# A change to a kernel

A Trainium2 kernel in raw Bass. Each change is traced through the code before it is run; then its result is given, and at the end why.

## The inputs

From the reference program:

~~~python
D_MODEL = 1024
BATCH = 1
SEQ = 128
DEPTH = 2
DEC_BATCH = 1
DEC_SEQ = 256
PAST_LEN = 128
GRID_W = 64
N_EVEN = (DEPTH + 1) // 2
N_ODD = DEPTH // 2
RMS_EPS = 1e-6
NEG_INF = -1e30
SSD_INNER = D_MODEL
SSD_HEADDIM = 64
SSD_HEADS = SSD_INNER // SSD_HEADDIM
SSD_GROUPS = 2
SSD_STATE = 128
SSD_CONV = 5
SSD_CHUNK = 128
SSD_XBC = SSD_INNER + 2 * SSD_GROUPS * SSD_STATE
HY_CH = D_MODEL
HY_ORDER = 2
HY_SHORT = 3
HY_BANDS = 16
HY_FEAT = 1 + 2 * HY_BANDS
HY_HID = 64
HY_MIN_DECAY = abs(math.log(1e-2) / 1.5)
HY_MAX_DECAY = abs(math.log(1e-2) / 0.3)
EVEN_IN = SSD_INNER + SSD_XBC + SSD_HEADS + 3 * HY_CH
EVEN_OUT = SSD_INNER + HY_CH
HEAD_DIM = 64
NA_HEADS = D_MODEL // 128
NA_WIDTH = NA_HEADS * HEAD_DIM
NA_WIN_R = 8
NA_WIN_C = 16
NA_QCB = 16
NA_KCB = NA_QCB + NA_WIN_C
MLA_HEADS = D_MODEL // 128
MLA_Q_RANK = D_MODEL // 4
MLA_KV_RANK = D_MODEL // 8
MLA_NOPE = 64
MLA_ROPE = 32
MLA_V = 64
MLA_QK = MLA_NOPE + MLA_ROPE
ROPE_FREQS = MLA_ROPE // 4
MOE_GROUPS = 4
~~~

The reference program's inputs, by name, type and shape:

~~~text
x_prompt: float32 [1, 128, 1024]
x_sample: float32 [1, 256, 1024]
state_ssd: float32 [1, 1, 2, 16, 64, 128]
cache_na_k: float32 [1, 1, 8, 128, 64]
cache_na_v: float32 [1, 1, 8, 128, 64]
cache_mla_ckv: float32 [1, 1, 128, 128]
cache_mla_krope: float32 [1, 1, 128, 32]
c: float32 [1, 1024]
c_ctx: float32 [1024]
w_ada: float32 [2, 1024, 6144]
b_ada: float32 [2, 6144]
norm_mix: float32 [2, 1024]
norm_ffn: float32 [2, 1024]
norm_final: float32 [1024]
ev_w_in: float32 [1, 1024, 5648]
ev_conv_w: float32 [1, 5, 1536]
ev_conv_b: float32 [1, 1536]
ssd_A_log: float32 [1, 2, 16]
ssd_dt_bias: float32 [1, 2, 16]
ssd_d: float32 [1, 16]
ssd_norm: float32 [1, 1024]
hy_conv_w: float32 [1, 3, 3072]
hy_conv_b: float32 [1, 3072]
hy_w1: float32 [1, 33, 64]
hy_b1: float32 [1, 64]
hy_w2: float32 [1, 64, 64]
hy_b2: float32 [1, 64]
hy_w3: float32 [1, 64, 4096]
hy_freq: float32 [1, 2, 64]
hy_bias: float32 [1, 2, 1024]
ev_w_out: float32 [1, 2048, 1024]
od_w_in: float32 [1, 1024, 1952]
mla_q_norm: float32 [1, 256]
mla_w_uq: float32 [1, 256, 768]
mla_kv_norm: float32 [1, 128]
mla_w_ukv: float32 [1, 128, 1024]
na_rel_bias: float32 [1, 8, 15, 31]
od_w_out: float32 [1, 1024, 1024]
moe_w_gr: float32 [2, 1024, 4]
moe_b_gr: float32 [2, 4]
moe_w_er: float32 [2, 1024, 32]
moe_b_er: float32 [2, 32]
moe_w_gate: float32 [2, 32, 1024, 256]
moe_w_up: float32 [2, 32, 1024, 256]
moe_w_down: float32 [2, 32, 256, 1024]
~~~

## The kernel

This version passes the check below. Parts that the changes do not touch are left out, as marked.

~~~python
from contextlib import ExitStack
import math
import numpy as np
import concourse.bass as bass
from concourse import mybir
F32 = mybir.dt.float32
I32 = mybir.dt.int32
BF16 = mybir.dt.bfloat16
ALU = mybir.AluOpType
ACT = mybir.ActivationFunctionType
AX_X = mybir.AxisListType.X
P = 128
D = 1024
KD = D // P
LP, LS = 128, 256
T = LP + LS
# ... lines 17 to 19 left out
HEADS, HDIM, STATE, GROUPS = 16, 64, 128, 2
# ... lines 21 to 24 left out
HY_TAPS, HY_HID, HY_FEAT, HY_BANDS = 3, 64, 33, 16
COL_XBC, COL_DT, COL_HY = D, D + XBC, D + XBC + HEADS
AH, AD = 8, 64
GRID_W, WIN_R, WIN_C = 64, 8, 16
ROPE = 32
QK = AD + ROPE
QR = 256
E, PERG, NG, HID = 32, 8, 4, 256
CAP = 64
# ... lines 34 to 41 left out
ROUNDS = T // CAP
BIG = 1e30
SLOT, NSLOT = 4096, 6
# ... lines 45 to 51 left out
    for kind in [("xbc",)] * 3 + [("z",)] * 2 + [("hy", q) for q in range(3) for _ in range(2)]:
# ... lines 53 to 74 left out
TURNS = [(kind, i, g) for kind in ("na", "ml") for g in range(AH // 2) for i in ("p", 0, 1)]
# ... lines 76 to 85 left out
def bank_plan():
# ... lines 87 to 98 left out
    def scaled(which, t, early="", own=(None, None)):
# ... lines 100 to 172 left out
        for t, bank in ((0, 6), (2, 7)):
# ... lines 174 to 231 left out
    def spread(l):
        job(("pick", l), "act", None, 7)
# ... lines 234 to 248 left out
    for c in range(8):
        job(("qk", c), "act", ("od", c // 4) if c % 4 == 3 else None)
# ... lines 251 to 266 left out
    for n in range(2):
        for a in range(2):
            job(("score", n, a), "act", None, 2 * n + a)
    for t in range(NT):
        job(("v", t), "act", ("od", 2) if t == 2 else None, (6, 7, 4)[t])
    for n in range(len(TURNS) + 1):
        if n + 2 < len(TURNS):
            for a in range(2):
                job(("score", n + 2, a), "act", None, (n + 2) % 2 * 2 + a)
        if n >= len(TURNS) - 1:
            job(("odout", 0, n - len(TURNS) + 1), "dve", None, n - len(TURNS) + 1)
        if n >= 1:
            job(("mixed", n - 1), "act", None, 6 + (n - 1) % 2)
# ... lines 280 to 298 left out
    at, held, banks, prior = 7, {}, [], []
    for i, (_, _, _, bank) in enumerate(PLAN):
# ... lines 301 to 310 left out
LAST_SCORES_NA = ("score", len(TURNS) // 2 - 1, 1)
LAST_MIXED = ("mixed", len(TURNS) - 1)
# ... lines 313 to 323 left out
assert max(NROWS) <= P
C_ID, C_LT, C_ONE, C_GT, C_LE, C_GE = (i * P for i in range(6))
NCST = 6 * P
def host_constants():
# ... lines 328 to 334 stand in the diff
        f = a[:, None] * (a[None, :] + 0.5) * th
        parts = [np.cos(f), -np.sin(f), np.cos(f).T / n, -np.sin(f).T / n]
        return np.stack([x.reshape(n // P, P, n).transpose(1, 0, 2).reshape(P, -1) for x in parts], 1)
    def halves(n):
        h = n // 2
        i = np.arange(h)
        even, odd = 2 * i, n - 1 - 2 * i
        a = np.arange(n, dtype=np.float64)[:, None]
        f = a * (even + 0.5) * math.pi / n
        filt = [np.cos(f)[0::2], np.cos(f)[1::2], -np.sin(f)[0::2], -np.sin(f)[1::2]]
        both = [(np.cos(x) + np.sin(x), np.cos(x) - np.sin(x))
# ... lines 346 to 348 left out
        return np.concatenate(filt + to + back, 1)
    dft_all = np.concatenate([dft(LP).reshape(P, -1), halves(LS)], 1).astype(np.float32)
    by_parity = np.concatenate([np.arange(0, LS, 2), np.arange(1, LS, 2)])
    def times(n):
        return np.linspace(0.0, 1.0, n)
    def feat(n):
        t = times(n)[:, None]
        w = 2.0 * math.pi * np.arange(n) / n
        bands = np.linspace(1e-4, HY_BANDS - 1, HY_BANDS)
        ang = w[:, None] * bands[None]
        return np.concatenate([t, np.cos(ang), -np.sin(ang)], -1).T
    feats = np.concatenate([feat(LP), feat(LS)[:, by_parity]], 1).astype(np.float32)
    deltas = np.linspace(abs(math.log(1e-2) / 1.5), abs(math.log(1e-2) / 0.3), D)
    t = np.concatenate([times(LP), times(LS)[by_parity]])
    decay = np.exp(-t[:, None] * deltas).astype(np.float32).reshape(NT, P, D)
    q = np.arange(LS) % GRID_W
    c0 = np.clip(q - WIN_C // 2, 0, GRID_W - WIN_C)
    ok = (q[None, :] >= c0[:, None]) & (q[None, :] < c0[:, None] + WIN_C)
    mask = np.where(ok, 0.0, -BIG).astype(np.float32).reshape(2, P, LS)[:, ::-1]
    nf = ROPE // 4
    inv = 10000.0 ** (-np.arange(nf) / nf)
    pos = np.stack([np.arange(LS) // GRID_W, np.arange(LS) % GRID_W])
    ang = pos[:, None, :] * inv[None, :, None]
    rope = np.stack([np.stack([np.cos(ang), np.cos(ang)], 1), np.stack([-np.sin(ang), np.sin(ang)], 1)])
    rope = np.tile(rope.reshape(2, ROPE, LS).transpose(1, 0, 2), (P // ROPE, 1, 1)).astype(np.float32)
    place = np.arange(CAP)
    spread = place % 8 * 8 + (place // 8 + place % 8) % 8
    slots = np.empty(T)
    for r in range(ROUNDS):
        slots[r * CAP + spread] = r * CAP + place
    slots = np.tile(slots, (P, 1)).astype(np.float32)
    entry = np.stack(np.broadcast_arrays((np.arange(NT) * P - 4096)[None, None, :], i[:, None, None] + 1, (np.arange(2) * T)[None, :, None]), -1)
    small = np.concatenate([np.tile(np.arange(ROUNDS) * CAP, (P, 1)), entry.reshape(P, -1), np.tile(8 - np.arange(8), (P, 1)),
                            np.where(i < HY_HID, 1, -1)[:, None]], 1).astype(np.float32)
# ... lines 383 to 389 stand in the diff
        sems = {}
        def S(name):
            if name not in sems:
                sems[name] = ctx.enter_context(nc.semaphore(name))
            return sems[name]
        def sb(name, shape, dt=F32):
            return ctx.enter_context(nc.sbuf_tensor(name, shape, dt))
        ring = sb("ring", [P, NSLOT * SLOT])
        xR = sb("xR", [P, NT, D])
# ... lines 399 to 406 left out
        small = sb("small", [P, ROUNDS + 6 * NT + PERG + 2 + NT])
        sgn, eps = small[:, -5:-4], small[:, -4:-3]
        counti = sb("counti", [P, 1], I32)
        ar = sb("arena", [P, 19744])
        psum = ctx.enter_context(nc.psum_tensor("bank", [P, 8, 512], F32))
        banks = [psum[:, i, :] for i in range(8)]
        gates_d = nc.dram_tensor("gates", (2, 2, 2, D), F32).ap()
        rows_d = [nc.dram_tensor("rows%d" % l, (T, D), F32).ap() for l in range(2)]
        outs_d = [nc.dram_tensor("expert_rows%d" % l, (2 * T, D), F32).ap() for l in range(2)]
        ident = cst[:, C_ID:C_ID + P]
        after, upto = cst[:, C_GT:C_GT + P], cst[:, C_LE:C_LE + P]
        before, since = cst[:, C_LT:C_LT + P], cst[:, C_GE:C_GE + P]
        ones = cst[:, C_ONE:C_ONE + P]
        def area(at, *shape):
            n = int(np.prod(shape))
            assert at + n <= 19744, (at, shape)
            v = ar[:, at:at + n]
            if len(shape) == 2:
                v = v.rearrange("p (a b) -> p a b", a=shape[0])
            if len(shape) == 3:
                v = v.rearrange("p (a b c) -> p a b c", a=shape[0], b=shape[1])
            return v
# ... lines 429 to 432 left out
        pick = scr[:, 512:536]
        ada_rows = rstdw[:, :]
        xn = {w: area(at, NT, D) for w, at in (("mix0", 8192), ("ffn0", 0), ("mix1", 14336), ("ffn1", 0))}
        unread = rstdw[:, 2 * P:4 * P].bitcast(BF16)
        nsum = scr[:, 618:624].rearrange("p (t h) -> p t h", t=NT)
        nrs = small[:, -3:]
        spare = scr[:, 511:512]
        gstage = area(14336, 2, 512)
        grows = (area(18432, D), area(2 * D, D))
# ... lines 442 to 444 left out
        xtok = area(7680, NT, D)
# ... lines 446 to 457 left out
        sent = area(15616, 4, D)
# ... lines 459 to 503 left out
        qT = area(0, 4, T)
        kT = area(1536, 4, 4 * P)
# ... lines 506 to 510 left out
        rope = area(8192, 2, LS)
# ... lines 512 to 517 left out
        vm = area(16384, 4, 512)
        ckto = area(18432, P)
        krto = area(18560, ROPE)
        ckctok = area(18592, P)
# ... lines 522 to 528 stand in the diff
        wqr = mla[:, 1024:1536].rearrange("p (k n) -> p k n", k=2)
        wk, wv = mla[:, 1536:2048], mla[:, 2048:2560]
        sqq = mla[:, 2560:3328].rearrange("p (k n) -> p k n", k=2)
        sqkv, rkv = mla[:, 3328:3712], mla[:, 3712:4096]
        nbias = ring[:, 4 * SLOT:5 * SLOT].rearrange("p (i h n) -> p i h n", i=2, h=AH)
# ... lines 534 to 536 left out
        qrot = heads_at[:, 0:2 * LS].rearrange("p (r n) -> p r n", r=2)
        oT = hT
# ... lines 539 to 541 left out
        ob, xsT, hidT = area(0, D), area(D, D), area(18528, HID)
        htok = area(3072, NT, D)
        onehots = [area(at, NT, T // 2).bitcast(BF16) for at in (18880, D)]
        rmask = area(18816, NT * E // 2).bitcast(BF16)
        rtok = area(18528, 3 * NT * E).bitcast(BF16).rearrange("p (c t e x) -> p c t e x", c=2, t=NT, x=3)
        rsc = area(0, D)
        ahead = [area(6144 + SLOT * i, SLOT) for i in range(3)]
        yg = [area(6144 + 2048 * t, 2, D) for t in range(NT)]
        gff_row, gfin_row = area(12288, 2, D)[0:1, :, :], area(2048, D)[0:1, :]
# ... lines 551 to 555 left out
        thr, entry = small[:, 0:ROUNDS], small[:, ROUNDS:ROUNDS + 6 * NT].rearrange("p (a x) -> p a x", x=3)
        tie = small[:, ROUNDS + 6 * NT:ROUNDS + 6 * NT + PERG]
# ... lines 558 to 575 left out
        def backwards(ap):
            step, n = ap.ap[-1]
            return bass.AP(ap.tensor, ap.offset + step * (n - 1), [*ap.ap[:-1], [-step, n]])
        done = S("pe_done")
        taken = {x: S(x + "_took") for x in ("act", "dve", "rows", "turn")}
        def full(eng, *name):
            eng.wait_ge(done, JOB[name] + 1)
        def took(eng, *name):
            i = JOB[name]
            if TAKER[i] == "none" and name[0] == "U":
                i += 1
            if TAKER[i] == "weighed":
                eng.wait_ge(S("weighed"), 2 * NT * name[1] + 4 * name[2] + name[3] + 1)
            elif TAKER[i] == "summed":
                eng.wait_ge(S("weighed"), 2 * NT * name[1] + 2 * name[2] + name[3] + 1)
            elif TAKER[i] in ("act_chunks", "dve_chunks"):
                chunk_taken(eng, TAKER[i][:3], int(name[1][-1]), 3)
            elif TAKER[i] == "first":
                first_taken(eng, name[3], 3)
            elif TAKER[i] != "none":
                eng.wait_ge(taken[TAKER[i]], RANK[i])
# ... lines 597 to 601 left out
        def bank(*name):
            return banks[BANK[JOB[name]]]
# ... lines 604 to 612 left out
        def block_source(b):
# ... lines 614 to 619 left out
            if b[0] == "hy":
                c0 = COL_HY + b[1] * D + b[2] * 512
# ... lines 622 to 648 left out
        def _(sp):
            for t in range(NT):
                src = A["x_prompt"][0] if t == 0 else A["x_sample"][0, (t - 1) * P:t * P, :]
                sp.dma_start(xR[:, t, :], src).then_inc(S("x_in"), 16)
            def static_load(k, first_after_experts):
                s = k % NSLOT
                if k == len(FIRST) - 1:
                    sp.wait_ge(done, JOB[LAST_SPEC_S] + 1)
                elif k == SSD_NEXT:
                    sp.wait_ge(done, JOB[("y", NT - 1, 3)] + 1)
                elif k >= NSLOT and not first_after_experts:
                    sp.wait_ge(done, LAST_USE[LOADS[k - NSLOT]] + 1)
                sp.dma_start(block_view(LOADS[k]), block_source(LOADS[k])).then_inc(S("full%d" % s), 16)
# ... lines 662 to 665 left out
            def halves(dst):
                return dst.rearrange("p (e m) -> p e m", e=2)
            def ahead_load(l, part):
                if l == 0:
                    sp.wait_ge(done, JOB[LAST_UTK if part == 0 else LAST_INV] + 1)
                else:
                    sp.wait_ge(done, JOB[LAST_MIXED] + 1)
                    sp.wait_ge(S("cache_out"), 64)
                sp.dma_start(halves(ahead[part]), expert_source(l, AHEAD, part)).then_inc(expert_sem(l, 2, part), 16)
            def first_load(l, m, part):
                s = 3 * m + part
                last = max(k for k in range(len(FIRST) if l == 0 else len(LOADS)) if k % NSLOT == s)
                if l == 0 and s == HY_SLOTS[0]:
                    sp.wait_ge(done, JOB[LAST_SPEC_S] + 1)
                elif l == 0 and s == HY_LENT:
                    sp.wait_ge(done, JOB[LAST_INV] + 1)
                elif l == 1 and s >= 3:
                    sp.wait_ge(done, JOB[(("vm", 3), LAST_SCORES_NA, LAST_MIXED)[s - 3]] + 1)
                elif LAST_USE[LOADS[last]] is None:
                    sp.wait_ge(S("wout_used"), LOADS[last][1] + 1)
                else:
                    sp.wait_ge(done, LAST_USE[LOADS[last]] + 1)
                sp.dma_start(halves(expert_place(m, part)), expert_source(l, m, part)).then_inc(expert_sem(l, m, part), 16)
            def late_load(l):
                sp.wait_ge(S("gather%d_0" % l), 16)
                sp.dma_start(halves(late), expert_source(l, 3, 0)).then_inc(expert_sem(l, 3, 0), 16)
            def next_load(l, used, n, b, pair, part):
                place = place_of(n, part, b)
                sp.wait_ge(S(("g_done%d", "gu_done%d", "down_done%d")[part] % l), used + 1)
                sp.dma_start(halves(expert_place(place, part)), expert_source(l, pair, part)).then_inc(expert_sem(l, place, part), 16)
            def expert_loads(l):
# ... lines 697 to 721 left out
                r = trips(sp, l)
                with sp.Fori(4, r - 2) as i:
# ... lines 724 to 732 left out
                sp.wait_ge(S("down_done%d" % l), len(PLACES[2]))
                sp.dma_start(halves(expert_place(2, 2)), expert_source(l, PAIRS - 2, 2)).then_inc(expert_sem(l, 2, 2), 16)
# ... lines 735 to 737 left out
            def row_loads(l, r):
                even, odd = sp.to_reg(16 * r), sp.to_reg(16 * r - 16)
                sp.wait_ge(S("stored%d_0" % l), even)
                sp.wait_ge(S("stored%d_1" % l), odd)
                src = outs_d[l].rearrange("(c t p) n -> t p c n", c=2, p=P)
                for h in range(2):
                    sp.dma_start(yg[0][:, :, wide(h)], src[0][:, :, wide(h)]).then_inc(S("yg0%d" % h), 16)
                for t in range(1, NT):
                    sp.dma_start(yg[t], src[t]).then_inc(S("yg%d" % t), 16)
            n1 = len(FIRST)
            first_k = LOAD_AT[("xbc", 0)]
            for k in range(n1 - 1):
                if k == first_k:
                    sp.dma_start(block_view(LOADS[k])[:, 0:4, :], block_source(LOADS[k])[:, 0:4, :]).then_inc(S("first_x_in"), 16)
                else:
                    static_load(k, False)
                if k + 1 == SSD_NEXT:
                    for l in range(2):
                        for c in range(2):
                            sp.dma_start(outs_d[l][c * T:(c + 1) * T, :], K["k_zero"]).then_inc(S("blank"), 16)
                if k == LOAD_AT[("ada", 0, 3)]:
                    sp.dma_start(block_view(("xbc", 0))[:, 4:8, :], block_source(("xbc", 0))[:, 4:8, :])\
# ... lines 760 to 762 left out
            for k in range(n1, len(LOADS)):
                s = k % NSLOT
                gone = 2 * r - (1 if s < 3 else 0)
                sp.wait_ge(S("down_done0") if s % 3 == 2 else S("gu_done0"), gone)
# ... lines 767 to 770 left out
        def _(pe):
# ... lines 772 to 779 left out
            def mm(out, lhsT, rhs, start, stop_):
                return nc.tensor.matmul(out, lhsT, rhs, start=start, stop=stop_, skip_group_check=True)
# ... lines 782 to 1010 left out
            def outputs(step, t, q):
# ... lines 1012 to 1015 left out
                for pair in range(2):
                    for term in range(2 if t else 1):
                        for side in range(2):
                            j = 2 * pair + side
                            o = ps[side * HDIM:(side + 1) * HDIM, pair * P:(pair + 1) * P]
                            hp = slice((4 * q + j) * HDIM, (4 * q + j + 1) * HDIM)
# ... lines 1022 to 1233 left out
            def moe(l):
# ... lines 1235 to 1344 left out
                ps = open_bank("pick", l)
# ... lines 1346 to 1360 left out
                took(pe, "pick", l)
# ... lines 1362 to 1404 left out
            for c in range(8):
                if c % 4 == 0:
                    arrived(("od", c // 4))
                project(("qk", c), block_view(("od", c // 4)), c % 4 * P, hT)
# ... lines 1409 to 1415 stand in the diff
                    ps = open_bank("ss", "kv")
                    pe.wait_ge(S("sq"), sq_base("kv") + 1)
                    mm(ps[:, 0:T], ones, sqkv, True, True).then_inc(done, 1)
            ps = open_bank("mctx")
# ... lines 1420 to 1444 left out
            ps = open_bank("ktok")
            took(pe, "qk", 7)
            for c in range(4):
# ... lines 1448 to 1454 stand in the diff
            def scores(n):
                kind, i, g = TURNS[n]
                q0 = 0 if i == "p" else LP + i * P
                ps = [open_bank("score", n, a) for a in range(2)]
                if kind == "na":
                    if n == 0:
                        took(pe, "kctx")
                    nk = P if i == "p" else LS + P
# ... lines 1463 to 1476 stand in the diff
                keys, nk = (slice(0, P), P) if i == "p" else (slice(P, 4 * P), 3 * P)
                for a in range(2):
                    hp = slice(a * AD, (a + 1) * AD)
                    mm(ps[a][:, 0:nk], qnT[hp, g, q0:q0 + P], knT[hp, g, keys], True, False)
                for a in range(2):
                    r, j = divmod(2 * g + a, P // ROPE)
                    rp = slice(j * ROPE, (j + 1) * ROPE)
                    nc.tensor.matmul(ps[a][:, 0:nk], qrT[rp, r, q0:q0 + P], krT[rp, keys], start=False, stop=True,
                                     tile_position=(j * ROPE, 0), skip_group_check=True).then_inc(done, 1)
            def turned(n):
                nk = 1 if TURNS[n][1] == "p" else 3
                pe.wait_ge(S("prob"), n + 1)
                for a in range(2):
                    ps = open_bank("turned", n, a)
                    for j in range(nk):
                        last = tr(ps[:, j * P:(j + 1) * P], prob[n % 3][:, a, j * P:(j + 1) * P])
                    last.then_inc(done, 1)
            def mixed(n):
                kind, i, g = TURNS[n]
                nk = 1 if i == "p" else 3
                ps = open_bank("mixed", n)
                for a in range(2):
                    took(pe, "turned", n, a)
                for j in range(nk):
                    for a in range(2):
                        hv = slice((2 * g + a) * AD, (2 * g + a + 1) * AD)
                        if kind == "na":
# ... lines 1504 to 1506 left out
                        last = mm(ps[a * AD:(a + 1) * AD, 0:P], v, probT[n % 2][:, a, j * P:(j + 1) * P], j == 0, j == nk - 1)
# ... lines 1508 to 1517 left out
            for n in range(len(TURNS) + 1):
# ... lines 1519 to 1524 left out
                if n >= 1:
                    mixed(n - 1)
# ... lines 1527 to 1532 left out
        def _(act):
            A_ = nc.scalar.activation
            def take_cst():
                act.dma_start(cst[:, :], K["k_cst"]).then_inc(S("cst_in"), 16)
            for i, tile in enumerate(ROWS):
                at = 0
                for name, n in tile:
# ... lines 1540 to 1542 left out
                    elif len(src.shape) == 2:
# ... lines 1544 to 1550 left out
            def root(which, width):
                full(act, "ss", which)
                A_(rstd, bank("ss", which)[:, 0:T], ACT.Sqrt, bias=eps[:, 0:1], scale=1.0 / width).then_inc(taken["act"], 1)
            squared = [0]
            def squares(t, h):
                A_(unread, xR[:, t, wide(h)], ACT.Square, scale=D ** -0.5, accum_out=nsum[:, t, h:h + 1]).then_inc(S("xsq"), 1)
# ... lines 1557 to 1564 left out
            def scale(which, t):
                act.wait_ge(S("xrs"), NT * NORMS.index(which) + t + 1)
                A_(xn[which][:, t, 0:512], xR[:, t, 0:512], ACT.Copy, scale=nrs[:, t:t + 1]).then_inc(S("xn0"), 1)
# ... lines 1568 to 1580 left out
            def ada(l, b0):
                if (l, b0 + 1) in ADA_ENDS:
# ... lines 1583 to 1585 left out
                    A_(ada_rows, bank("adaw", l, b0 + 1)[:, :], ACT.Copy).then_inc(taken["act"], 1)
# ... lines 1587 to 1621 left out
            for c in range(KX + 1):
                if c < KX:
# ... lines 1624 to 1628 left out
                    A_(cpad[:, c % 2, 2 * PAD + LP:2 * PAD + T], ps[:, LP:T], ACT.Copy).then_inc(taken["act"], 1)
                    ada_after("xbc", c)
                if c:
                    act.wait_ge(S("conv"), c)
                    A_(xbcT[:, c - 1, 0:LP], cacc[:, (c - 1) % 2, 0:LP], ACT.Silu)
                    A_(xbcT[:, c - 1, LP:T], cacc[:, (c - 1) % 2, LP + PAD:T + PAD], ACT.Silu).then_inc(S("xbc"), 1)
# ... lines 1635 to 1695 left out
            def pad_chunk(c):
# ... lines 1697 to 1699 left out
                A_(hpad[:, c % 2, 2 + LP:2 + T], ps[:, LP:T], ACT.Copy).then_inc(taken["act"], 1)
# ... lines 1701 to 1710 left out
            for c in range(3 * KD):
# ... lines 1712 to 1714 left out
                if ("hy", c // KD, c % KD) in F_AFTER:
                    i = F_AFTER[("hy", c // KD, c % KD)]
                    act.wait_ge(S("farg"), i + 1)
                    dst = h1[0:HY_HID, :] if i == 0 else hsP
                    src = farg[0:HY_HID, :] if i == 0 else farg
                    A_(dst, src, ACT.Sin).then_inc(S("fsin"), 1)
# ... lines 1721 to 1753 left out
            def moe(l):
                which, name = "ffn%d" % l, ("wout", "odout")[l]
                for t in range(NT):
# ... lines 1757 to 1763 left out
                    scale(which, t)
# ... lines 1765 to 1810 left out
                for t in range(1, NT):
                    A_(diag0[:, t, :], ident, ACT.Copy, scale=ysw[:, t:t + 1])
                full(act, "pick", l)
                A_(pick_slot, bank("pick", l)[:, 0:T].rearrange("p (t n) -> p t n", t=NT), ACT.Copy).then_inc(taken["act"], 1)
# ... lines 1815 to 1817 left out
                for h in range(2):
                    act.wait_ge(S("yg0%d" % h), 16 * (l + 1))
                    A_(yg[0][:, 0, wide(h)], yg[0][:, 0, wide(h)], ACT.Copy, scale=ysw[:, 0:1]).then_inc(S("first_choice"), 1)
# ... lines 1821 to 1828 left out
                if l == 0:
                    scale("mix1", 0)
                measure(1)
                if l == 0:
                    take_scaled("mix1", 0)
                    scale("mix1", 1)
                    measure(2)
                    scale("mix1", 2)
# ... lines 1837 to 1845 left out
            A_(krsum, bank("kr")[:, 0:T], ACT.Copy).then_inc(taken["act"], 1)
            took(act, "lat", 2)
            for k in range(2):
                A_(sqq[:, k, :], latT[:, k, :], ACT.Square).then_inc(S("sq"), 1)
# ... lines 1850 to 1857 stand in the diff
                if c == 2:
                    root("q", QR)
                    full(act, "ss", "kv")
                    A_(rkv, bank("ss", "kv")[:, 0:T], ACT.Sqrt, bias=eps[:, 0:1], scale=1.0 / P).then_inc(taken["act"], 1)
# ... lines 1862 to 1883 left out
            full(act, "kctx")
            A_(kT[:, :, T:T + P], bank("kctx")[:, :].rearrange("p (c n) -> p c n", c=4), ACT.Copy).then_inc(taken["act"], 1)
            took(act, "kctx")
            act.dma_start(outs[3][0, 0].rearrange("h t c -> t h c"), ktok.rearrange("p (h c) -> p h c", h=AH)).then_inc(S("cache_out"), 16)
# ... lines 1888 to 1894 stand in the diff
                for a in range(2):
                    A_(prob[b][:, a, 0:w], bank("score", n, a)[:, 0:w], ACT.Exp, bias=nrows[:, b, 1, a:a + 1], scale=scale,
                       accum_out=nrows[:, b, 2, a:a + 1]).then_inc(taken["act"], 1)
            def take_turned(n):
                w = (1 if TURNS[n][1] == "p" else 3) * P
                full(act, "turned", n, 0)
                if n >= 2:
                    full(act, "mixed", n - 2)
                A_(probT[n % 2][:, 0, 0:w], bank("turned", n, 0)[:, 0:w], ACT.Copy).then_inc(taken["turn"], 1)
            def take_mixed(n):
# ... lines 1905 to 1911 stand in the diff
                full(act, "v", t)
                A_(vtok[:, t, :], bank("v", t)[:, :], ACT.Copy).then_inc(taken["act"], 1)
            took(act, "v", 0)
            act.dma_start(outs[4][0, 0].rearrange("h t c -> t h c"), vtok[:, 0, :].rearrange("p (h c) -> p h c", h=AH)).then_inc(S("cache_out"), 16)
# ... lines 1916 to 1923 left out
            for t in range(NT):
                dst = outs[0][0] if t == 0 else outs[1][0, (t - 1) * P:t * P, :]
                for h in range(2):
                    act.wait_ge(S("fin%d" % t), h + 1)
                    act.dma_start(dst[:, wide(h)], xR[:, t, wide(h)]).then_inc(S("y_out"), 16)
# ... lines 1929 to 1931 left out
        def _(dve):
            TT, TS, STT = nc.vector.tensor_tensor, nc.vector.tensor_scalar, nc.vector.scalar_tensor_tensor
            COPY, RED = nc.vector.tensor_copy, nc.vector.tensor_reduce
            link = Chain(dve, "dve_chain")
            mult, add, sub = ALU.mult, ALU.add, ALU.subtract
            def col(name, i):
# ... lines 1938 to 1944 left out
            def ada(l, b0):
                if (l, b0 + 1) in ADA_ENDS:
                    first = ADA_ENDS[(l, b0 + 1)]
                    n = b0 + 2 - first
                    full(dve, "ada", l, b0 + 1)
                    bias = par[:, PAR["b_ada"] + l * 48 + 4 * first:PAR["b_ada"] + l * 48 + 4 * (first + n)]
                    sums = bank("ada", l, b0 + 1)[:, 0:8 * n].rearrange("p (m b v) -> p b m v", m=4, b=n)
# ... lines 1952 to 1963 left out
            def root(which, t):
# ... lines 1965 to 1968 left out
                if which != "final":
                    TS(xn[which][:, t, 512:D], xR[:, t, 512:D], nrs[:, t:t + 1], None, mult).then_inc(S("xn1"), 1)
# ... lines 1971 to 2059 left out
            def enter_state(d):
                dst = (1, 2)[d]
# ... lines 2062 to 2077 left out
            def state_terms(t, d):
# ... lines 2079 to 2082 left out
                for g in range(2):
# ... lines 2084 to 2086 left out
                    dst = ps if d else yoffs[t - 1][g]
# ... lines 2088 to 2125 left out
            def norm_product(k):
                STT(out=szT[:, k, :], in0=szT[:, k, :], scalar=col("ssd_norm", k), in1=rstd, op0=mult, op1=mult).then_inc(S("yn"), 1)
# ... lines 2128 to 2145 left out
            for c in range(3 * KD):
# ... lines 2147 to 2149 left out
                dst = (u0T, p1T, hyT)[q][:, k, :]
# ... lines 2151 to 2220 left out
            def prompt_gate(b, o):
                full(dve, "inv", b, o, 0, 0)
                dst = (p1T if o == 0 else hyT)[:, 4 * b:4 * b + 4, cols(0)]
                take(TT(dst, dst, by_chunk(bank("inv", b, o, 0, 0)[:, :]), mult))
            def sample_gate(b, o):
# ... lines 2226 to 2228 left out
                dst = (p1T if o == 0 else hyT)[:, 4 * b:4 * b + 4, :]
# ... lines 2230 to 2259 left out
            def moe(l):
# ... lines 2261 to 2325 left out
                link(RED(cm, cmp_[:, 1:ROUNDS], AX_X, add))
                COPY(counti[:, :], cm).then_inc(S("trips%d" % l), 1)
                tb, sf = rsc[:, 780:876], rsc[:, 876:972]
                def table(name, first, n):
# ... lines 2330 to 2332 left out
                    link(RED(tb[:, cs], ts[:, :, 0:2], AX_X, add))
# ... lines 2334 to 2338 left out
                link(RED(gs_, rsc_g.rearrange("p (t g) -> p t g", t=NT), AX_X, add))
# ... lines 2340 to 2365 left out
                for t in range(NT):
                    for e in range(2):
                        for c, dst in enumerate((pick_tok, pick_slot)):
                            i = NT * c + t
                            last = TS(dst[:, t, e * CAP:(e + 1) * CAP], slotrow[:, 0:CAP], last_pos[:, i:i + 1], last_w[:, 2 * i + e:2 * i + e + 1],
# ... lines 2371 to 2415 left out
                    take_scaled("mix1", 2)
                else:
                    combine(2, 1)
                    root("final", 1)
# ... lines 2420 to 2432 stand in the diff
                for a in range(2):
                    took(dve, "score", n, a)
                link(nc.vector.reciprocal(nrows[:, b, 3, :], nrows[:, b, 2, :]))
                for a in range(2):
                    last = TS(prob[b][:, a, 0:w], prob[b][:, a, 0:w], nrows[:, b, 3, a:a + 1], None, mult)
                last.then_inc(S("prob"), 1)
            def take_turned(n):
                w = (1 if TURNS[n][1] == "p" else 3) * P
                full(dve, "turned", n, 1)
                if n >= 2:
                    full(dve, "mixed", n - 2)
# ... lines 2444 to 2450 stand in the diff
            TT(krot, krot, sin, mult)
            link(TT(kr, kr, cos, mult))
            TT(kr, kr, krot, add).then_inc(S("roped"), 1)
# ... lines 2454 to 2456 left out
            for k in range(2):
                STT(out=latT[:, k, :], in0=latT[:, k, :], scalar=col("mla_q_norm", k), in1=rstd, op0=mult, op1=mult).then_inc(S("qn"), 1)
            took(dve, "ss", "kv")
            link(nc.vector.reciprocal(rkv, rkv))
            STT(out=ckvT[:, 0:T], in0=latT[:, 2, :], scalar=col("mla_kv_norm", 0), in1=rkv, op0=mult, op1=mult).then_inc(S("ckvn"), 1)
            took(dve, "qr", 1)
            full(dve, "qk", 7)
            qr = qrT[:, :, LP:T]
# ... lines 2465 to 2488 left out
        def _(pool):
            dma = pool.dma_start
            dma(small[:, 0:-4], K["k_small"]).then_inc(S("small_in"), 16)
            dma(pick, K["k_pick"]).then_inc(S("small_in"), 16)
            with nc.allow_non_contiguous_dma(reason="a few small parameters"):
                dma(d2[0:KD, :], A["ssd_d"][0].rearrange("(c h) -> c h", h=2)).then_inc(S("d2_in"), 16)
            nc.gpsimd.memset(wdtt, 0.0).then_inc(S("dt0"), 1)
            pool.wait_ge(S("dt0"), 1)
            dma(wdtt[:, :, 0:HEADS], A["ev_w_in"][0, :, COL_DT:COL_DT + HEADS].rearrange("(k p) n -> p k n", p=P)).then_inc(S("dtin"), 16)
            dma(brow, A["ssd_dt_bias"][0].partition_broadcast(P)).then_inc(S("dtin"), 16)
            dma(arow, A["ssd_A_log"][0].partition_broadcast(P)).then_inc(S("dtin"), 16)
            full(pool, "z", 0)
            for d in range(2):
                dma(stok[d], A["state_ssd"][0, 0, d].rearrange("(c h) q n -> (h q) c n", h=2)).then_inc(S("sinit_in"), 16)
# ... lines 2503 to 2509 left out
            def enter_state(d):
                src, dst, t = ((0, 1, 1), (3, 2, 2))[d]
                took(pool, "sinit", 1, 1)
                tot = wexp[:, t, 32 + d * HEADS:32 + (d + 1) * HEADS]
                nc.gpsimd.tensor_tensor(sent[:, dst, :].rearrange("p (h c) -> p h c", h=HEADS),
# ... lines 2515 to 2531 left out
            with nc.allow_non_contiguous_dma(reason="a few small parameters"):
                dma(dft, K["k_dft"]).then_inc(S("hyc_in"), 16)
                dma(w1t[0:HY_FEAT, :], A["hy_w1"][0]).then_inc(S("hyc_in"), 16)
                dma(featt[0:HY_FEAT, :], K["k_feat"]).then_inc(S("hyc_in"), 16)
                for j in range(2):
                    dma(w2t[0:HY_HID, j * HY_HID:(j + 1) * HY_HID], A["hy_w2"][0]).then_inc(S("hyc_in"), 16)
                for src, c, n in ((A["hy_b1"][0], 0, 1), (A["hy_freq"][0, 0], 1, 1), (A["hy_b2"][0], 2, 2), (A["hy_freq"][0, 1], 3, 2)):
                    for j in range(n):
                        dma(fpar[j * HY_HID:(j + 1) * HY_HID, c:c + 1], src.rearrange("(p o) -> p o", o=1)).then_inc(S("hyc_in"), 16)
            w3 = A["hy_w3"][0].rearrange("a (o d n) -> a d o n", o=2, d=2)
            for which, (block, b) in enumerate(((LOADS[HY_PARAMS[0]], 0), (LOADS[HY_PARAMS[1]], 1))):
# ... lines 2543 to 2552 left out
                dma(decay[b], K["k_decay"][:, :, b * 512:(b + 1) * 512].rearrange("t p n -> p t n")).then_inc(S("hypar%d_in" % which), 16)
# ... lines 2554 to 2566 left out
            def moe(l):
                took(pool, *(LAST_INV if l == 0 else LAST_SCORES_NA))
                def gate_row(v):
                    dma(grows[v], gates_d[l, 0, v].partition_broadcast(P)).then_inc(S("gates_in"), 16)
# ... lines 2571 to 2578 left out
                dma(wr[:, :, 0:NG], A["moe_w_gr"][l].rearrange("(k p) n -> p k n", p=P)).then_inc(sem, 16)
                dma(wr[:, :, NG:NG + E], A["moe_w_er"][l].rearrange("(k p) n -> p k n", p=P)).then_inc(sem, 16)
                dma(rbias[:, 0:NG], A["moe_b_gr"][l].partition_broadcast(P)).then_inc(sem, 16)
                dma(rbias[:, NG:NG + E], A["moe_b_er"][l].partition_broadcast(P)).then_inc(sem, 16)
                dma(slotrow, K["k_slots"]).then_inc(sem, 16)
                for dst, src in ((before16, before), (ones16, ones)):
                    nc.gpsimd.tensor_copy(dst, src)
# ... lines 2586 to 2626 left out
                dma(gff_row, gates_d[l, 1].unsqueeze(0)).then_inc(S("rows_gff_in"), 16)
                if l == 1:
                    dma(gfin_row, A["norm_final"].unsqueeze(0)).then_inc(S("rows_gff_in"), 16)
# ... lines 2630 to 2645 left out
            moe(0)
            pool.wait_ge(S("xup"), 5)
            pool.wait_ge(S("xup2"), 1)
            dma(kctok.rearrange("p (h c) -> p h c", h=AH), A["cache_na_k"][0, 0].rearrange("h t c -> t h c")).then_inc(S("nactx_in"), 16)
# ... lines 2650 to 2656 stand in the diff
            full(pool, "kr")
            wq = A["mla_w_uq"][0].rearrange("(k p) (h c) -> p k h c", p=P, h=AH)
            wkv = A["mla_w_ukv"][0].rearrange("p (h c) -> p h c", h=AH)
            for k in range(2):
                dma(wqr[:, k, :].rearrange("p (h c) -> p h c", h=AH), wq[:, k, :, AD:QK]).then_inc(S("wmla_in"), 16)
                dma(wqn[:, k, :].rearrange("p (h c) -> p h c", h=AH), wq[:, k, :, 0:AD]).then_inc(S("wmla_in"), 16)
            dma(wk.rearrange("p (h c) -> p h c", h=AH), wkv[:, :, 0:AD]).then_inc(S("wmla_in"), 16)
            dma(wv.rearrange("p (h c) -> p h c", h=AH), wkv[:, :, AD:2 * AD]).then_inc(S("wmla_in"), 16)
            def bias_load(i, h):
                tab = A["na_rel_bias"]
                for pr_ in range(2):
                    base = h * 465 + (6 - 2 * i + pr_) * 31 - (GRID_W - WIN_C)
                    src = bass.AP(tab.tensor, base, [[1, GRID_W], [31, LS // GRID_W], [1, GRID_W]])
                    dst = nbias[pr_ * GRID_W:(pr_ + 1) * GRID_W, i, h, :].rearrange("p (a c) -> p a c", a=LS // GRID_W)
                    dma(dst, src).then_inc(S("nbias"), 16)
            full(pool, "qk", 3)
# ... lines 2673 to 2679 stand in the diff
                    .then_inc(S("nmasked"), 1)
            moe(1)
_INS = ['x_prompt', 'x_sample', 'state_ssd', 'cache_na_k', 'cache_na_v', 'cache_mla_ckv', 'cache_mla_krope', 'c', 'c_ctx',
# ... lines 2683 to 2686 left out
_OUTS = [(1, LP, D), (1, LS, D), (1, 1, 2, HEADS, HDIM, STATE), (1, 1, AH, LP, AD), (1, 1, AH, LP, AD),
         (1, 1, LP, P), (1, 1, LP, ROPE)]
def kernel(**inputs):
# ... lines 2690 to 2695 left out
    for name in _INS:
        a = _np.ascontiguousarray(inputs[name])
        arrays[f"in_{name}_dram"] = a
        given[name] = nc.dram_tensor(f"in_{name}_dram", a.shape, _mybir.dt.from_np(a.dtype), kind="ExternalInput").ap()
    for name, a in host_constants().items():
        a = _np.ascontiguousarray(a)
        arrays[f"in_{name}_dram"] = a
        consts[name] = nc.dram_tensor(f"in_{name}_dram", a.shape, _mybir.dt.from_np(a.dtype), kind="ExternalInput").ap()
    for i, shape in enumerate(_OUTS):
        outs.append(nc.dram_tensor(f"out_{i}_dram", shape, _mybir.dt.float32, kind="ExternalOutput").ap())
# ... lines 2706 to 2708 left out
~~~

## The check

Each version is built for the chip and then run in the instruction-level simulator with its race detector on. The run must end, and the outputs must be finite and agree with the reference within bounds. A version can fail by a data race, a semaphore race, a deadlock, NaN or inf, wrong values, a read of memory that it has not written, or a refusal by the build. The simulator fills memory that was never written with NaN and refuses most reads of bytes that still belong to an earlier tile. The race detector takes semaphore waits and drains, with what follows from them, as order. Queue order serves between TensorE's matmuls and transposes, except in the row-tile case below; on another engine it does not order a compute instruction's write after an earlier compute instruction's read, whatever the distance. It also counts as data races, when nothing orders them, two engines on one PSUM bank and 32-partition quadrant, reads included; two matmuls from different row tiles of one tiling mode into one bank and quadrant; and two Pool instructions in which different Q7 cores both read or both write the same 16 partitions, the cores being counted from each operand's start partition. A wait on an engine's compute instruction covers its earlier compute instructions. Most reads of SBUF or PSUM bytes last written under another tensor's name are refused, padding included.

## Change 1, to the kernel above

~~~diff
--- before.py
+++ after.py
@@ -328,7 +328,6 @@
     i = np.arange(P)
     row, col = i[:, None], i[None, :]
     cst = np.concatenate([row == col, row < col, np.ones((P, P)), row > col, row <= col, row >= col], 1).astype(np.float32)
-    rev = (8 * (row + col == P - 1)).astype(np.float32)
     def dft(n):
         th = math.pi / n
         a = np.arange(n, dtype=np.float64)
@@ -383,7 +382,7 @@
     pick = (i[:, None] % 32 == np.arange(24)[None]).astype(np.float32)
     quad = (row % ROPE == col % ROPE).astype(np.float32)
     return {"k_quad": quad, "k_cst": cst, "k_dft": dft_all, "k_feat": feats, "k_decay": decay, "k_mask": mask, "k_rope": rope,
-            "k_slots": slots, "k_small": small, "k_rev": rev, "k_pick": pick, "k_zero": np.zeros((T, D), np.float32)}
+            "k_slots": slots, "k_small": small, "k_pick": pick, "k_zero": np.zeros((T, D), np.float32)}
 SWAP = [i ^ (ROPE // 4) for i in range(ROPE)]
 def build_kernel(nc, A, K, outs):
     with ExitStack() as ctx:
@@ -522,7 +521,6 @@
         krctok = area(18720, P // ROPE, ROPE)
         nrows = scr[:, 576:600].rearrange("p (b x a) -> p b x a", b=3, x=4)
         krot = area(18904, LS)
-        rev = area(19160, P)
         nmask = scr[:, 0:512].rearrange("p (i n) -> p i n", i=2)
         mla = ring[:, 3 * SLOT:4 * SLOT]
         wqn = mla[:, 0:1024].rearrange("p (k n) -> p k n", k=2)
@@ -1409,7 +1407,7 @@
                 if c == 0:
                     ps = open_bank("lat", 3)
                     took(pe, "kr")
-                    pe.wait_ge(S("nactx_in"), 16 * 6)
+                    pe.wait_ge(S("nactx_in"), 16 * 5)
                     mm(ps[:, 0:T], quad, krsum, True, True).then_inc(done, 1)
                 if c == 2:
                     sum_squares("q", sqq, 2)
@@ -1448,7 +1446,7 @@
                 last = tr(ps[:, c * P:(c + 1) * P], kT[:, c, 0:P])
             last.then_inc(done, 1)
             ps = open_bank("kctx")
-            pe.wait_ge(S("nactx_in"), 16 * 6)
+            pe.wait_ge(S("nactx_in"), 16 * 5)
             for c in range(4):
                 last = tr(ps[:, c * P:(c + 1) * P], kctok[:, c * P:(c + 1) * P])
             last.then_inc(done, 1)
@@ -1463,14 +1461,7 @@
                     k0 = 0 if i == "p" else LP
                     for a in range(2):
                         hp = slice(a * AD, (a + 1) * AD)
-                        last = mm(ps[a][:, 0:nk], qT[hp, g, q0:q0 + P], kT[hp, g, k0:k0 + nk], True, i == "p")
-                        if i == "p":
-                            last.then_inc(done, 1)
-                    if i != "p":
-                        if g == 0:
-                            pe.wait_ge(S("nmasked"), i + 1)
-                        for a in range(2):
-                            mm(ps[a][:, 0:LS], rev, nbias[:, i, 2 * g + a, :], False, True).then_inc(done, 1)
+                        mm(ps[a][:, 0:nk], qT[hp, g, q0:q0 + P], kT[hp, g, k0:k0 + nk], True, True).then_inc(done, 1)
                     return
                 if g == 0 and i == "p":
                     pe.wait_ge(S("roped"), 2)
@@ -1850,8 +1841,12 @@
             A_(sqkv, latT[:, 2, :], ACT.Square).then_inc(S("sq"), 1)
             for c in range(8):
                 full(act, "qk", c)
-                dst = qT[:, c, :] if c < 4 else kT[:, c - 4, 0:T]
-                A_(dst, bank("qk", c)[:, 0:T], ACT.Copy).then_inc(taken["act"], 1)
+                if c < 4:
+                    A_(qT[:, c, 0:LP], bank("qk", c)[:, 0:LP], ACT.Copy, scale=AD ** -0.5)
+                    A_(backwards(qT[:, c, LP:T].rearrange("p (i n) -> p i n", i=2)), bank("qk", c)[:, LP:T].rearrange("p (i n) -> p i n", i=2),
+                       ACT.Copy, scale=AD ** -0.5).then_inc(taken["act"], 1)
+                else:
+                    A_(kT[:, c - 4, 0:T], bank("qk", c)[:, 0:T], ACT.Copy).then_inc(taken["act"], 1)
                 if c == 0:
                     full(act, "lat", 3)
                     A_(krT[:, 0:T], bank("lat", 3)[:, 0:T], ACT.Copy).then_inc(taken["act"], 1)
@@ -1888,7 +1883,7 @@
             def exps(n):
                 kind, i, g = TURNS[n]
                 b, w = n % 3, (1 if i == "p" else 3) * P
-                scale = (AD if kind == "na" else QK) ** -0.5
+                scale = 1.0 if kind == "na" else QK ** -0.5
                 act.wait_ge(S("negm"), n + 1)
                 if n >= 3:
                     full(act, "turned", n - 3, 1)
@@ -1905,7 +1900,8 @@
                 kind, i, g = TURNS[n]
                 q0 = 0 if i == "p" else LP + i * P
                 full(act, "mixed", n)
-                A_(oT[:, (0 if kind == "na" else 4) + g, q0:q0 + P], bank("mixed", n)[:, 0:P], ACT.Copy).then_inc(taken["act"], 1)
+                dst = oT[:, (0 if kind == "na" else 4) + g, q0:q0 + P]
+                A_(backwards(dst) if kind == "na" and i != "p" else dst, bank("mixed", n)[:, 0:P], ACT.Copy).then_inc(taken["act"], 1)
             for n in range(2):
                 exps(n)
             for t in range(NT):
@@ -2420,13 +2416,24 @@
             def top_scores(n):
                 kind, i, g = TURNS[n]
                 b, w = n % 3, (1 if i == "p" else 3) * P
-                scale = (AD if kind == "na" else QK) ** -0.5
+                scale = 1.0 if kind == "na" else QK ** -0.5
                 for a in range(2):
                     full(dve, "score", n, a)
                 if n >= 3:
                     took(dve, "score", n - 3, 1)
                 b0 = BANK[JOB[("score", n, 0)]]
-                link(RED(nrows[:, b, 0, :], psum[:, b0:b0 + 2, 0:w], AX_X, ALU.max))
+                if kind == "na" and i != "p":
+                    if g == 0:
+                        dve.wait_ge(S("nmasked"), i + 1)
+                    link(RED(nrows[:, b, 1, :], psum[:, b0:b0 + 2, LS:w], AX_X, ALU.max))
+                    for a in range(2):
+                        sc = bank("score", n, a)[:, 0:LS]
+                        last = nc.vector.tensor_tensor_reduce(out=sc, in0=sc, in1=nbias[:, i, 2 * g + a, :], scale=1.0,
+                                                              scalar=nrows[:, b, 1, a:a + 1], op0=add, op1=ALU.max,
+                                                              accum_out=nrows[:, b, 0, a:a + 1])
+                    link(last)
+                else:
+                    link(RED(nrows[:, b, 0, :], psum[:, b0:b0 + 2, 0:w], AX_X, ALU.max))
                 TS(nrows[:, b, 1, :], nrows[:, b, 0, :], -scale, None, mult).then_inc(S("negm"), 1)
             def normalise(n):
                 b, w = n % 3, (1 if TURNS[n][1] == "p" else 3) * P
@@ -2444,7 +2451,7 @@
                 take(COPY(probT[n % 2][:, 1, 0:w], bank("turned", n, 1)[:, 0:w]))
             moe(0)
             took(dve, "lat", 3)
-            dve.wait_ge(S("nactx_in"), 16 * 6)
+            dve.wait_ge(S("nactx_in"), 16 * 5)
             cos, sin = rope[:, 0, :], rope[:, 1, :]
             kr = krT[:, LP:T]
             link(nc.vector.stream_shuffle(krot, kr, SWAP))
@@ -2650,7 +2657,6 @@
             dma(vctok.rearrange("p (h c) -> p h c", h=AH), A["cache_na_v"][0, 0].rearrange("h t c -> t h c")).then_inc(S("nactx_in"), 16)
             dma(nmask, K["k_mask"].rearrange("i p n -> p i n")).then_inc(S("nactx_in"), 16)
             dma(rope, K["k_rope"]).then_inc(S("nactx_in"), 16)
-            dma(rev, K["k_rev"]).then_inc(S("nactx_in"), 16)
             dma(quad, K["k_quad"]).then_inc(S("nactx_in"), 16)
             dma(ckctok, A["cache_mla_ckv"][0, 0]).then_inc(S("mctx_in"), 16)
             dma(krctok, A["cache_mla_krope"][0, 0].unsqueeze(1).to_broadcast([P, P // ROPE, ROPE])).then_inc(S("mctx_in"), 16)
@@ -2673,7 +2679,7 @@
             for i in range(2):
                 for h in range(AH):
                     bias_load(i, h)
-            pool.wait_ge(S("nactx_in"), 16 * 6)
+            pool.wait_ge(S("nactx_in"), 16 * 5)
             for i in range(2):
                 pool.wait_ge(S("nbias"), 16 * 2 * AH * 2)
                 nc.gpsimd.tensor_tensor(nbias[:, i], nbias[:, i], nmask[:, i, :].unsqueeze(1).to_broadcast([P, AH, LS]), ALU.add)\
~~~

### Trace

1. The hunks, in order.
- Host: `rev` (8 times the anti-diagonal) and `k_rev` go.
- Arena: `rev = area(19160, P)` goes.
- PE waits on `nactx_in` (before `quad`, before `kctok`) fall from 16*6 to 16*5.
- `scores(n)`, na branch: the `rev` x `nbias` matmul and PE's wait on `nmasked` go. Each of the two matmuls is closed and increments `done`.
- ACT: `qT` is scaled by 1/8, and its sample part is written backwards per 128-column tile.
- `exps`: scale is 1.0 for na.
- `take_mixed`: na sample output is written backwards into `oT`.
- DVE `top_scores`: waits on `nmasked`, reduces the context columns, then runs `tensor_tensor_reduce` over PSUM and `nbias`, in place in PSUM.
- DVE's `nactx_in` wait becomes 16*5.
- Pool: the `rev` DMA goes and its wait becomes 16*5.

2. `nactx_in` count. The remaining DMAs are `kctok`, `vctok`, `nmask`, `rope` and `quad`: five, so 80. All four printed waits ask for 80. `ckctok` and `krctok` use `mctx_in`. No printed wait still asks for 96.

3. Does the reversed order agree? Host `mask` is stored `[:, ::-1]`, so partition p holds query 127-p. `bias_load` has partition step 1 in the table where a query's own row would run the other way, and the old `rev` product delivered 8*nbias[127-m] to row m. Now `qT[:, c, LP:T].rearrange("p (i n) -> p i n", i=2)` has dims [128,2],[1,128]. `backwards` moves the offset by 127 and steps -1, so column j of tile i holds query 127-j. Score row j is query 127-j, and nbias row j is the same query. The bias is added directly.

4. Scale. Formerly (qk + 8*bias)/8; now qk/8 + bias with scale 1.0. The prompt part of `qT` also gets `AD ** -0.5` and scale 1.0 in both `exps` and `top_scores`. `kT` stays unscaled, so `ktok`, which is stored to outs[3], keeps its values. The two agree.

5. Output. Row j of the probabilities becomes column j of `probT`, then column j of `mixed`. `backwards(dst)` on `oT[:, g, q0:q0+P]` puts column j at q0+127-j, undoing the reversal. Prompt and ml turns keep the plain destination. The ml path reads `qnT` and `qrT`, not the reversed `qT`.

6. Increments. For c < 4 the first ACTIVATE has none and the second increments `taken["act"]`: one per job, as before. A wait on it covers the earlier instruction on ACT. In `scores`, two `done` increments per turn in the order a=0, a=1 match the plan. The two row halves write different banks.

7. DVE chain at n=1 (g=0, i=0, b=1). `full` on both score banks; `nmasked` >= 1. `RED` of columns 256:384 in both banks gives `nrows[:,1,1,:]`, and `link` waits for it. Two `tensor_tensor_reduce`, each with a single PSUM tensor input `sc` and an SBUF `nbias`; the scalar is an SBUF column and the output is fp32 in PSUM. `accum_out` goes to `nrows[:,1,0,a]`. Seeding the max with the context max gives the whole-row max. `link(last)` orders both before the `TS` that overwrites `nrows[:,1,1,:]`. ACT reads PSUM only after `negm` >= 2, so the in-place writes are finished. Reuse of `nrows` at n=4 follows `took(dve, "score", 1, 1)`, so exps(1) has ended. This closes.

8. `nmasked` for i=1 arrives first at n=2, where DVE asks for 2; later turns inherit the wait. Pool masks after `full(pool, "qk", 3)` and its DMAs, none of which needs a score, so no cycle appears.

9. The reader of `nbias` has moved from PE to DVE. Who overwrites those bytes, and on which wait? `nbias = ring[:, 4 * SLOT:5 * SLOT]`, two tiles by 8 heads by 256 = 4096 words, the whole of ring slot 4. TURNS runs kind, g, i, so n=11 is ("na", 1, 3), the last na turn, and DVE reads `nbias[:, 1, 6, :]` and `nbias[:, 1, 7, :]` there.

10. In `first_load(l, m, part)` for l=1, m=1, part=1, s = 4. The branch `elif l == 1 and s >= 3` picks `LAST_SCORES_NA` = ("score", 11, 1), and SP waits `done >= JOB[...] + 1`. Formerly that `done` increment sat on the last matmul reading `nbias`, so the wait covered the final read. Now it sits on the q·k matmul. DVE's own `full(dve, "score", 11, 1)` waits for that same value before it even starts reading `nbias`. SP's DMA into slot 4 and DVE's two reads are thus released by the same event, with nothing between them.

11. Could another SP wait supply the order? Slot 3 waits for ("vm", 3), a PE job. Slot 5's `LAST_MIXED` wait would cover DVE's work if it came before slot 4, as would `ahead_load(1, ...)`. The order inside `expert_loads` is left out, and so is `expert_place`; the per-slot waits at growing job numbers point to slot 4 being issued before slot 5. A separate slot-4 wait on the last na score would have no purpose if the `LAST_MIXED` wait preceded it.

12. Pool's `moe(1)` uses `took(pool, *LAST_SCORES_NA)`, which waits for the taker on ACT, hence after `negm` 12 and DVE's reads. That side is ordered, but it does not hold SP's queue.

13. Weighing. Values, counts and operand rules close. The unclosed point is the slot-4 expert DMA write against DVE's reads of `nbias` at turn 11, unordered on every schedule given the printed wait. The forecast is a data race report; wrong bias values would only be its consequence.

Verdict before the run: it fails with a data race (chance of passing: 7 in 100).

### Result

The version failed with a data race.

~~~text
RaceCondition: Single-core race (core 0)
WRITE(ring) without proper synchronization with prior op READ(ring) which is DVE instruction #725, but this WRITE is only synchronized with DVE instructions through #723. The current op is SDMA packets on HWDGE queue of SP (qSPDynamicHW) engines 0,1,2,3,4,5,6,7,8,9,10,11,12,13,14,15 (#107 on engine 0).
Prior Instruction I-7733 : DVE TENSOR_TENSOR_REDUCE_ADD_MAX wait:S[dve_chain]>=264 out=[dt.float32@bank_set:[[4096, 128], [1, 256]], dt.float32@scr_set+584:[[624, 128], [1, 1]]] in=[dt.float32@bank_set:[[4096, 128], [1, 256]], dt.float32@ring_set+17920:[[24576, 128], [1, 256]], dt.float32@scr_set+586:[[624, 128], [1, 1]], 1] isa_opcode=174 verify=True op_name=TENSOR_TENSOR_REDUCE_ADD_MAX rd1_en=True subdim=0 shape=CustomDveShape.TTSS imm2=0.0 row=1 perf_max=0 stateful=False 
Current Instruction I-300 :  SP DMACopy wait:S[pe_done]>=377 out=[dt.float32@ring_set+16384:[[24576, 128], [2048, 2], [1, 2048]]] in=[dt.float32@in_moe_w_up_dram_set+8912896:[[2048, 128], [262144, 2], [1, 2048]]] queue=qSPDynamicHW mode=Copy oob_is_err=True cce_op=AluOpType.bypass single_packet=False ant_dge_precooked=True  update:S[expert1_1_1]+=16
~~~

## Trying a fix

Step 10 found it. SP's `pe_done` >= 377 wait guards the slot-4 write (`ring` + 16384, `expert1_1_1`). The read of DVE #725 at 17920 is `nbias[:, 0, 6]`, turn 10, with order only through #723; turn 11 is equally open. SP must await the ACT taker.

~~~diff
--- before.py
+++ after.py
@@ -678,6 +678,8 @@
                 elif l == 0 and s == HY_LENT:
                     sp.wait_ge(done, JOB[LAST_INV] + 1)
+                elif l == 1 and s == 4:
+                    took(sp, *LAST_SCORES_NA)
                 elif l == 1 and s >= 3:
-                    sp.wait_ge(done, JOB[(("vm", 3), LAST_SCORES_NA, LAST_MIXED)[s - 3]] + 1)
+                    sp.wait_ge(done, JOB[("vm", 3) if s == 3 else LAST_MIXED] + 1)
                 elif LAST_USE[LOADS[last]] is None:
                     sp.wait_ge(S("wout_used"), LOADS[last][1] + 1)
~~~

The ACT count behind `took` for score 11 follows `negm` >= 12, whose `TS` comes after the linked reductions of turns 10 and 11, so every DVE read of `nbias` precedes the DMA. Pool's `moe(1)` already uses this wait. Turn 11 needs nothing from slot 4's new contents, so a cycle is unlikely. The remaining risk is a second race or a value error in the new reduction that the first race hid. Chance of passing: 87 in 100.

The patched version passed the check.

The run confirms that the patched version passes, although it was not run on a chip. The patch cures the fault and keeps the whole change. The wait for the bias reads is needed; beyond them it also holds the slot-4 load until the exps of turn 11 are done. So the sentence "SP must await the ACT taker" asks for more than the fault does: SP could wait for `negm` >= 12 instead, which already follows the last bias read; no run tried that. The lines that set `RANK` and define `Chain` are left out, so the try took the count behind `took` and the wait in `link` from their use elsewhere. The run ended, so the cycle called unlikely did not occur.

## Why change 1 failed

In the passing kernel the `done` increment that SP waited for in `first_load(1, 1, 1)` sat on the matmul reading `nbias`, so the wait itself covered the last read. The deciding rule is the check's: semaphore waits, with what follows from them, make order. A chip could be harmed: by the Trainium skill's page "DMA: Bandwidth & Descriptors" the DMA engines do not wait on semaphores, and any semaphore wait happens on the issuing sequencer before dispatch; SP's wait here does not follow DVE's reads, so expert weights could replace bias before DVE reads it (not run).

The trace in hindsight. Step 10 decided it, with the release of the slot-4 write and of DVE's two reads at turn 11 by one event. Step 13 is incomplete: "DVE's reads of `nbias` at turn 11" leaves out turn 10, whose head-6 read is the reported one. That read is released by an earlier `done` count than the write, but nothing that SP waits for follows its end. Step 11 rested on the left-out order in `expert_loads` and on a guess; the result settles that no earlier wait on SP covered DVE's read. Step 12 held, and its wait is the one that the patched version gives to SP. The count of four waits at 80 in step 2, n = 11 in step 9, and `negm` 12 in step 12 recount correctly.

To carry over. When a change moves the last read of a buffer from one engine to another, list every wait that frees that buffer for overwriting, and check that each counts an event that is ordered after the new reader's last read. The old reader's semaphore still serves where the counted event follows that read, as `LAST_MIXED` does here.
